# A change to a kernel

A Trainium2 kernel in Tile. Each change is traced through the code before it is run; then its result is given, and at the end why.

## The inputs

From the reference program:

~~~python
D_MODEL = 1024
BATCH = 1
SEQ = 512
DEPTH = 2
GRID_W = 64
CTX_LEN = 256
N_MIXERS = 2
N_CONV_LAYERS = (DEPTH + N_MIXERS - 1) // N_MIXERS
N_ATTN_LAYERS = DEPTH // N_MIXERS
HEAD_DIM = 128
N_HEADS = D_MODEL // HEAD_DIM
N_KV_HEADS = N_HEADS // 4
GQA_GROUP = N_HEADS // N_KV_HEADS
QKV_DIM = (N_HEADS + 2 * N_KV_HEADS) * HEAD_DIM
ROPE_THETA = 10000.0
ROPE_FREQS = HEAD_DIM // 4
Q_BLOCK = 128
D_FF = 2816
CONV_WIDTH = 3
N_SUBLAYERS = 3
N_MOD = 3
NORM_EPS = 1e-6
MACARON_WEIGHT = 0.5
kernel_name = "hybrid_conv_gqa_macaron_dit"
_drawn_inputs = setup_inputs
def setup_inputs(seed: int = 0) -> dict:
    key = jax.random.key(seed)
    ks = jax.random.split(key, 20)
    d, f = D_MODEL, D_FF
    nrm = jax.random.normal
    return {
        "x": nrm(ks[0], (BATCH, SEQ, d), jnp.float32),
        "c": nrm(ks[1], (BATCH, d), jnp.float32),
        "ctx": nrm(ks[2], (BATCH, CTX_LEN, d), jnp.float32),
        "c_ctx": nrm(ks[3], (d,), jnp.float32),
        "ada_w": nrm(ks[4], (DEPTH, d, N_SUBLAYERS * N_MOD * d), jnp.float32) * (0.5 * d ** -0.5),
        "ada_b": nrm(ks[5], (DEPTH, N_SUBLAYERS * N_MOD * d), jnp.float32) * 0.02,
        "norm_g": 1.0 + 0.02 * nrm(ks[6], (DEPTH, N_SUBLAYERS, d), jnp.float32),
        "final_g": 1.0 + 0.02 * nrm(ks[7], (d,), jnp.float32),
        "ffn_w_in": nrm(ks[8], (DEPTH, 2, d, 2 * f), jnp.float32) * d ** -0.5,
        "ffn_w_out": nrm(ks[9], (DEPTH, 2, f, d), jnp.float32) * f ** -0.5,
        "conv_w_in": nrm(ks[10], (N_CONV_LAYERS, d, 3 * d), jnp.float32) * d ** -0.5,
        "conv_w": nrm(ks[11], (N_CONV_LAYERS, CONV_WIDTH, d), jnp.float32) * CONV_WIDTH ** -0.5,
        "conv_w_out": nrm(ks[12], (N_CONV_LAYERS, d, d), jnp.float32) * d ** -0.5,
        "attn_w_qkv": nrm(ks[13], (N_ATTN_LAYERS, d, QKV_DIM), jnp.float32) * d ** -0.5,
        "attn_q_g": 1.0 + 0.02 * nrm(ks[14], (N_ATTN_LAYERS, HEAD_DIM), jnp.float32),
        "attn_k_g": 1.0 + 0.02 * nrm(ks[15], (N_ATTN_LAYERS, HEAD_DIM), jnp.float32),
        "attn_w_o": nrm(ks[16], (N_ATTN_LAYERS, N_HEADS * HEAD_DIM, d), jnp.float32) * (N_HEADS * HEAD_DIM) ** -0.5,
    }
def setup_inputs(seed=0):
    import zlib
    import numpy as np
    out = dict(_drawn_inputs(seed))
    spreads = {}
    factors = {'ctx': 5.278, 'norm_g': 4.064, 'final_g': 2.861, 'attn_q_g': 8.0, 'attn_k_g': 8.0}
    for name, (base, spread) in spreads.items():
        noise = np.random.default_rng([zlib.crc32(name.encode()), seed]).standard_normal(out[name].shape)
        drawn = base * np.exp(spread * noise) if base else spread * noise
        out[name] = __import__('jax').numpy.asarray(drawn.astype(out[name].dtype))
    for name, factor in factors.items():
        out[name] = (out[name] * factor).astype(out[name].dtype)
    return out
~~~

## The kernel

This version passes the check below. Parts that the changes do not touch are left out, as marked.

~~~python
import numpy as np
from contextlib import ExitStack, contextmanager
import concourse.bass as bass
import concourse.tile as tile
from concourse import mybir
from concourse._compat import with_exitstack
from concourse.masks import make_identity
F32 = mybir.dt.float32
F32R = mybir.dt.float32r
BF16 = mybir.dt.bfloat16
AF = mybir.ActivationFunctionType
ALU = mybir.AluOpType
AX = mybir.AxisListType
PSUM = bass.MemoryType.PSUM
P = 128
D = 1024
KC = D // P
F = 2816
FC = F // P
NL = 512
NX = 256
NT = NL + NX
NH = NT // 2
# ... lines 24 to 30 left out
FFN_PARTS = (2, 4, 4, 4, 4, 4)
LAST_PARTS = (3, 3, 4, 4, 4, 4)
FFN_DIRECT, CONV_DIRECT, BOOT_DIRECT, LAST_DIRECT = 2, 3, 3, 3
# ... lines 34 to 40 left out
BOTH = ((0, NL), (NL, NX))
HALVES = ((0, NL // 2), (NL // 2, NL // 2))
LAST = ((0, 384), (384, 128))
TOKENS = ((0, NH), (NH, NH))
# ... lines 45 to 51 left out
PRODUCTS = {"M1": ("A11", "B11", "A"), "M2": ("A12", "B21", "B"), "M3": ("S4", "B22", "C"), "M4": ("A22", "T4", "A"),
            "M5": ("S1", "T1", "C"), "M6": ("S2", "T2", "A"), "M7": ("S3", "T3", "A")}
T_SLOTS = {"B11": (0, 1), "B21": (2, 3), "B12": (4, 5), "T4": (4, 5), "T1": (6, 7), "B22": (8, 9), "T2": (10, 11), "T3": (12, 13)}
LAST_T_SLOTS = {**T_SLOTS, "T1": (12, 13), "T3": (6, 7)}
F_SLOTS = {(0, 0): 12, (1, 0): 13, (0, 1): 10, (1, 1): 11}
LAST_F_SLOTS = {**F_SLOTS, (0, 0): 6, (1, 0): 7}
# ... lines 58 to 60 left out
WARM = (26, 3, 6)
# ... lines 62 to 66 left out
def segments(off, n):
    out = []
    if off < NL:
        out.append((LAT, off, min(off + n, NL) - off))
    if off + n > NL:
        out.append((CTX, max(off, NL), off + n - max(off, NL)))
    return out
def product_order(count, parts, direct, boot=False):
    ends = {}
    at = 0
# ... lines 77 to 80 left out
    def done(c):
        if c in ends:
            order.append((ends[c], "out"))
# ... lines 84 to 93 left out
    for c in range(direct + 1, count):
        order += [(c, "M1"), (c, "M2"), (c - 1, "M7"), (c, "M5"), (c, "M6"), (c - 1, "M4")]
        if c == count - 1:
            order.append((c, "M7"))
        order.append((c - 1, "M3"))
        done(c - 1)
    order += [(count - 1, "M4"), (count - 1, "M3")]
    done(count - 1)
    return order
@with_exitstack
def backbone(ctx: ExitStack, tc: tile.TileContext, a: dict, out: bass.AP):
# ... lines 105 to 107 left out
    xp = ctx.enter_context(tc.tile_pool(name="xp", bufs=1))
    tmp = ctx.enter_context(tc.tile_pool(name="tmp", bufs=4))
    wp = ctx.enter_context(tc.tile_pool(name="wp", bufs=3))
# ... lines 111 to 121 left out
    def ptile(name, shape=(P, 512)):
        pool, tag = bank[name]
        return pool.tile(list(shape), F32, name=f"ps_{name}", tag=tag)
    packed = ctile("packed", [P, sum(n for _, n in VECTORS)])
    nc.sync.dma_start(packed, a["vectors"])
    vec, at = {}, 0
# ... lines 128 to 148 left out
    def slot(n, shape, name, dt=F32R):
        return xp.tile([P, *shape], dt, name=name, tag=f"T{n}")
# ... lines 151 to 156 left out
    def raw_add(src, shape, users):
        raws.append((src, shape, users))
# ... lines 159 to 163 left out
            t = wp.tile([P, D], F32, name=f"raw{n}", tag="raw", bufs=RAWS)[:, : u * k * P]
# ... lines 165 to 169 left out
    def raw_used(n):
        raw_tiles[n][1] -= 1
        if not raw_tiles[n][1]:
            raw_tiles.pop(n)
# ... lines 174 to 194 left out
    def w_fill(most=1 << 30):
        end = state["next"] + most
        while state["next"] < min(len(stream), end):
# ... lines 198 to 209 left out
            ready.append((where, dst))
# ... lines 211 to 215 left out
    def w_get(most=1 << 30):
# ... lines 217 to 220 left out
        taken.append(where)
# ... lines 222 to 230 left out
    def add_plain(raw, u, ks, where=None, event=None):
# ... lines 232 to 234 left out
        stream.append((event, where, ks.stop - ks.start, make))
# ... lines 236 to 241 left out
    def add_out(w, k0, npart, held=None, key="", events=(None, None), extra=None, event=None):
# ... lines 243 to 251 left out
    def add_products(key, sources, order, parts, direct, out_w, held, home=None):
        raw = {}
# ... lines 254 to 261 left out
        for c, m in order:
            if m == "first":
                for q in range(4):
                    for cc in range(direct):
                        stream.append((None, home(cc, q), 4, None))
# ... lines 267 to 282 left out
    def add_product(g, u, m):
# ... lines 284 to 308 left out
        stream.append((None, None, 4, make))
    ffn_order = {boot: product_order(FC, FFN_PARTS, BOOT_DIRECT if boot else FFN_DIRECT, boot) for boot in (False, True)}
    last_order = product_order(FC, LAST_PARTS, LAST_DIRECT)
# ... lines 312 to 315 left out
    def starts(parts):
        out = [0]
        for n in parts:
            out.append(out[-1] + n)
        return out
    def o_place(g, m):
        if g == 0:
            return None, "late" if m >= 4 else None
        if m < 4:
            return ("home", ("o", m)), "late"
# ... lines 326 to 328 left out
    def w_list():
        f0 = starts(LAST_PARTS)
# ... lines 331 to 337 left out
        ffn_products(0, 0, lambda c, q: ("home", ("late", 3 * q + c)) if 3 * q + c >= GRANULES else None)
# ... lines 339 to 354 left out
        add_products("f12", sources, last_order, LAST_PARTS, LAST_DIRECT, lambda p: (a["ffn_w_out"][3], f0[p], LAST_PARTS[p]), LAST_HELD)
# ... lines 356 to 360 left out
    def ada_setup(bp):
# ... lines 362 to 368 left out
        boot_tiles["sums"] = bp.tile([P, 4, 2], F32, name="ads", tag="ads")
# ... lines 370 to 376 left out
    def ada_direct(n, loaded):
        ps = ptile("B")
# ... lines 379 to 386 left out
        pt = ptile("S" if n == 4 else "B", (P, 4, P))
        for j in range(4):
            pe.transpose(pt[:, j, :], row[:, j * P : (j + 1) * P], boot_tiles["ident"])
        yield
        sums = boot_tiles["sums"]
        dve.tensor_reduce(out=sums, in_=pt.rearrange("p j (g c) -> p j c g", g=4)[:, :, :2, :], axis=AX.X, op=ALU.add)
        if n < 4:
            ks = slice(2 * n, 2 * n + 2)
            dve.tensor_tensor(out=mods[0][:, 0:2, ks, :], in0=sums.rearrange("p (m k) v -> p m k v", m=2), in1=ada_b[:, 0, 0:2, ks].unsqueeze(3).to_broadcast((P, 2, 2, 2)), op=ALU.add)
            dve.scalar_tensor_tensor(out=scl[:, ks, :], in0=mods[0][:, 1, ks, :], scalar=1.0, in1=norm_g[:, 0, 0, ks].unsqueeze(2).to_broadcast((P, 2, 2)), op0=ALU.add, op1=ALU.mult)
            if n == 3:
                ada_done.update((0, hm) for hm in range(4))
        else:
            ks = slice(4 * (n - 4), 4 * (n - 4) + 4)
            dve.tensor_tensor(out=mods[0][:, 2, ks, :], in0=sums, in1=ada_b[:, 0, 2, ks].unsqueeze(2).to_broadcast((P, 4, 2)), op=ALU.add)
# ... lines 402 to 404 left out
    def ada_next(n):
        if n < ahead["limit"]:
            i, m, k, c0 = ada_blocks[n]
            pool, tag = (tmp, "r") if ahead["key"] == "c01" else (ahead["pool"], "aw")
            w = ada_loaded[n] = pool.tile([P, HALF], F32, name=f"aw{i}_{m}_{k}_{c0}", tag=tag, bufs=ADA_DEPTH[ahead["key"]])
            nc.sync.dma_start(w, a["ada_t"][i, m, k, :, c0 : c0 + HALF])
    def ada_block(n, v, nv):
        while n not in ada_loaded:
            ada_next(ada_freed.pop(0))
# ... lines 414 to 419 left out
        if v == nv - 1:
            ada_loaded.pop(n)
            ada_freed.append(n + ADA_DEPTH[ahead["key"]])
            if k == KC - 1 and c0:
                ada_done.update({(i, 2 * m), (i, 2 * m + 1)})
# ... lines 425 to 433 left out
    def ada_list():
        vectors = [(i, m) for i in range(2) for m in range(9) if i or m > 2]
        t0 = 0
        for key, t1 in ADA_BY.items():
            first = len(ada_blocks)
            tasks = ada_tasks[key] = []
            for c0 in (0, HALF):
                if c0:
                    tasks += [lambda: rows_load(HALF)] + [rest] * 8 + [rows_silu] + [rest] * 3
                for i, m in vectors[t0:t1]:
                    nv = mod_groups(i, m)
                    for k in range(KC):
                        tasks += [lambda n=len(ada_blocks), v=v, nv=nv: ada_block(n, v, nv) for v in range(nv)]
                        ada_blocks.append((i, m, k, c0))
            ada_range[key] = first, len(ada_blocks)
            t0 = t1
    def bg_start(key, pool, slots):
        tasks = ada_tasks.pop(key, [])
        pace.update(tasks=tasks, steps=len(tasks), done=0, now=0, slots=slots, total=sum(slots.values()))
        if tasks:
            ahead.update(pool=pool, key=key, start=ada_range[key][0], limit=ada_range[key][1])
    def bg(at):
        while ada_freed:
            ada_next(ada_freed.pop(0))
# ... lines 458 to 466 left out
        pace["now"] += pace["slots"].get(at, 0)
        due = min(pace["steps"], -(-pace["steps"] * pace["now"] // pace["total"]))
# ... lines 469 to 492 left out
    def preload_ln_exp():
        tc.keep_in_program_order(act.preload_act_table_set(LN_EXP))
    def rsqrt(r, ps, rows, n, dim):
        y = tmp.tile([P, NL], F32, name="y", tag="t")[:rows, :n]
        act.activation(y, ps, AF.Ln, scale=1.0 / dim)
# ... lines 498 to 507 left out
    def rstd_of(th, tl, n, dim, r):
        ps = ptile("S")[:, :n]
        pe.matmul(ps, ones_r, th, start=True, stop=False)
        pe.matmul(ps, ones_r, tl, start=False, stop=True)
# ... lines 512 to 544 left out
    H_SLOTS = {"full": ((0, 1, 2, 3), (4, 5, 8, 9), 2, NT), "lat": ((0, 1, 2), (3, 6, 7), 3, NL)}
    def norm_steps(i, s, grp, rs, layout):
        off, n = grp
        his, los, per, width = H_SLOTS[layout]
        late = []
        def low():
            m, t = late.pop()
            shifted_low(hl[m][:, off : off + n], hh[m][:, off : off + n], i, s, grp, m, t)
        def step(m):
            if off == 0 and m % per == 0:
                h2 = slot(his[m // per], [per, width], f"h{m}")
                l2 = slot(los[m // per], [per, width], f"hl{m}")
                for q in range(min(per, KC - m)):
                    hh[m + q], hl[m + q] = h2[:, q, :], l2[:, q, :]
            t = scaled(grp, rs[0], m)
            shifted(hh[m][:, off : off + n], i, s, grp, m, t)
            if late:
                low()
            late.append((m, t))
            if m == KC - 1:
                low()
        return [lambda m=m: step(m) for m in range(KC)]
    lay = dict(n=NH, tokens=TOKENS, groups=BOTH, total=NT, T=T_SLOTS, F=F_SLOTS)
    T, full = {}, {}
    region = []
    def in_order():
        region.append(ExitStack())
        region[0].enter_context(tc.manual_schedule(engines=BOOT_ORDERED))
    def free_order():
        region.pop().close()
    def t_tiles(name):
        T[name] = [slot(n, [4, lay["n"]], f"t{name}{z}") for n, z in zip(lay["T"][name], "hl")]
    def t_split(name, src, ks):
        split(T[name][0][:, ks], T[name][1][:, ks], src[:, ks])
# ... lines 579 to 585 left out
    def opening(i, s):
        one, two = lay["tokens"]
# ... lines 588 to 590 left out
        def normed(half, tok, p):
            if p == 0:
                full[half, tok] = slot(lay["F"][half, tok], [4, lay["n"]], f"f{half}{tok}", F32)
            off, n = lay["tokens"][tok]
            m = 4 * half + PAIRS[p].start
            dve.tensor_tensor(out=full[half, tok][:, PAIRS[p]], in0=xs(slice(m, m + 2), off, n), in1=rs[lay["tokens"][tok]].unsqueeze(1).to_broadcast((P, 2, n)), op=ALU.mult)
        def modulated(half, tok, p, mode=None):
            off, n = lay["tokens"][tok]
            for k in range(PAIRS[p].start, PAIRS[p].stop):
                m = 4 * half + k
                for v, o, w in segments(off, n):
                    at = full[half, tok][:, k, o - off : o - off + w]
# ... lines 603 to 607 left out
        def parted(half, tok, p, which="both"):
# ... lines 609 to 611 left out
            hi, lo = T[name][0][:, PAIRS[p]], T[name][1][:, PAIRS[p]]
            src = full[half, tok][:, PAIRS[p]]
# ... lines 614 to 617 left out
        def entered(m, which):
            half, k = divmod(m, 4)
            at = full[half, 0][:, k]
            if k == 0 and which == "hi":
                t_tiles(f"B{half + 1}1")
            hi, lo = (t[:, k] for t in T[f"B{half + 1}1"])
# ... lines 624 to 628 left out
                act.activation(at, at, AF.Identity, scale=scale, bias=shift)
                act.activation(hi, at, AF.Copy)
            else:
                dve.tensor_tensor(out=lo, in0=at, in1=hi.bitcast(F32), op=ALU.subtract)
        def minus(o, x, y, p):
            dve.tensor_tensor(out=o[:, PAIRS[p]], in0=x[:, PAIRS[p]], in1=y[:, PAIRS[p]], op=ALU.subtract)
        def sums(which, p):
            if which == "T1":
                minus(full[0, 0], full[0, 1], full[0, 0], p)
            elif which == "T2":
# ... lines 639 to 649 stand in the diff
                t_tiles(which)
            t_split(which, full[which] if which in full else full[0, 0], PAIRS[p])
        def squares(tok, ms):
            for m in ms:
                sq_add(m, lay["tokens"][tok])
        def parts(tok):
            rs["parts", tok] = norm_parts(lay["tokens"][tok])
        def root(tok):
            rstd(lay["tokens"][tok], rs["parts", tok])
        def start():
            full.clear()
# ... lines 661 to 663 left out
        return dict(evict=evict, start=start, squares=squares, parts=parts, root=root, normed=normed, entered=entered, modulated=modulated, parted=parted, sums=sums, sum_parted=sum_parted)
    def mm3(ps, wh, wl, xh, xl, first, last, **kw):
        pe.matmul(ps, wh, xh, start=first, stop=False, **kw)
        pe.matmul(ps, wh, xl, start=False, stop=False, **kw)
        pe.matmul(ps, wl, xh, start=False, stop=last, **kw)
    def banks(grp, count, own=False):
        off, n = grp
        got = []
        tag = "A" if off == 0 else "B"
        if n > 256 or own:
            return [ptile(tag) for _ in range(count)]
        for c in range(0, count, 2):
            t = ptile(tag, (P, 2, 256))
# ... lines 677 to 686 stand in the diff
        off, n = grp
        up = list(zip(units, ps))
        order = [(k, q) for k in range(KC) for q in up] if interleave else [(k, q) for q in up for k in range(KC)]
        for q, (k, (unit, p)) in enumerate(order):
            hook = hooks.get(q, mid if 2 * q == len(order) else None)
            if hook:
                hook()
            wh, wl = unit[k // 4]
            mm3(p[:, :n], wh[:, k % 4, :], wl[:, k % 4, :], hh[k][:, off : off + n], hl[k][:, off : off + n], k == 0, k == KC - 1)
    def w_units(count):
        return [[w_get(), w_get()] for _ in range(count)]
    pending = []
    gates = []
    def settle():
        while pending:
            pending.pop(0)()
# ... lines 703 to 709 stand in the diff
                mm3(ps[u][:, :n], wh[:, f, :], wl[:, f, :], gh[f][:, off : off + n], gl[f][:, off : off + n], f == 0, f == npart - 1)
            if gates:
                gates.pop()()
            for m, p in zip(ms, ps):
                for v, o, w in segments(off, n):
                    x = xs(m, o, w)
                    dve.scalar_tensor_tensor(out=x, in0=p[:, o - off : o - off + w], scalar=gat[:, m, v : v + 1], in1=x, op0=ALU.mult, op1=ALU.add)
        held = []
        major = width == 3
        for m0 in range(0, KC, width):
            ms = range(m0, min(m0 + width, KC))
            units = [w_get() for _ in ms]
            if after:
                run(passes[0], ms, units, major)
                held.append((ms, units))
                for m in ms:
                    sq_add(m, passes[0])
                if m0 < KC // 2 <= m0 + width:
                    preload_ln_exp()
# ... lines 729 to 731 left out
            else:
                for grp in groups:
                    run(grp, ms, units, major)
                    major = False
                    yield
                w_done()
            major = False
        if after:
            in_order()
            steps = iter(after(passes[0], norm_parts(passes[0])))
# ... lines 742 to 744 left out
            for j in range(0, KC, n2):
                ms, units = zip(*flat[j : j + n2])
                run(passes[1], ms, units, False)
                for what, n in behind.get(j, ()):
                    if what == "norm":
                        for _ in range(n):
                            for step in [next(steps, None)]:
                                if step:
                                    step()
# ... lines 754 to 756 left out
            for step in steps:
                step()
            w_done()
            held_tiles.clear()
            pending.extend(after(passes[1], norm_parts(passes[1])))
# ... lines 762 to 765 left out
    def out_close(gh, gl, npart, op):
        one, two = lay["tokens"]
        def run(grp, ms, units, major=False):
            off, n = grp
            ps = out_banks(grp, len(ms))
            todo = [(f, u) for f in range(npart) for u in range(len(ms))] if major else [(f, u) for u in range(len(ms)) for f in range(npart)]
            for f, u in todo:
                wh, wl = units[u]
                mm3(ps[u][:, :n], wh[:, f, :], wl[:, f, :], gh[f][:, off : off + n], gl[f][:, off : off + n], f == 0, f == npart - 1)
            for m, p in zip(ms, ps):
                for v, o, w in segments(off, n):
                    x = xs(m, o, w)
                    dve.scalar_tensor_tensor(out=x, in0=p[:, o - off : o - off + w], scalar=gat[:, m, v : v + 1], in1=x, op0=ALU.mult, op1=ALU.add)
        in_order()
        held = []
        for m0 in range(0, KC, 3):
            ms = range(m0, min(m0 + 3, KC))
            units = [w_get(2) for _ in ms]
            run(one, ms, units, m0 == 0)
            held += zip(ms, units)
            op["squares"](0, ms)
            if m0 == 3:
                preload_ln_exp()
# ... lines 789 to 795 left out
        for m, unit in held:
            run(two, [m], [unit])
            for name, *args in behind.get(m, ()):
# ... lines 799 to 801 left out
    def attention_close(old, new, units, op):
        one, two = lay["tokens"]
# ... lines 804 to 810 left out
        for m in range(KC):
            fresh.append(w_get(0))
            add_heads(one, m, [(fresh[m], new)], out_banks(one, 1)[0])
# ... lines 814 to 818 left out
        for m in range(KC):
            unit, where = units[m]
            add_heads(two, m, [(unit, old), (fresh[m], new)], out_banks(two, 1)[0])
            taken.extend(where)
            w_done()
            for name, *args in behind.get(m, ()):
# ... lines 825 to 827 left out
    def add_heads(grp, m, sources, ps):
        off, n = grp
        todo = [(*unit, oh[f], ol[f], f) for unit, (oh, ol) in sources for f in range(4)]
        for q, (wh, wl, xh, xl, f) in enumerate(todo):
            mm3(ps[:, :n], wh[:, f, :], wl[:, f, :], xh[:, off : off + n], xl[:, off : off + n], q == 0, q == len(todo) - 1)
        if gates:
            gates.pop()()
        x = xs(m, off, n)
        dve.scalar_tensor_tensor(out=x, in0=ps[:, :n], scalar=gat[:, m, 0:1], in1=x, op0=ALU.mult, op1=ALU.add)
    OPENING = {(0, 0): [("squares", 1, [7])], (0, 2): [("parts", 1)], (2, 0): [("root", 1)],
               (2, 1): [("normed", 0, 1, 0), ("modulated", 0, 1, 0, "short"), ("parted", 0, 1, 0, "hi"), ("normed", 0, 1, 1)],
               (2, 2): [("modulated", 0, 1, 1, "short"), ("parted", 0, 1, 0, "lo"), ("parted", 0, 1, 1, "hi"), ("normed", 1, 1, 0)],
               (2, 3): [("modulated", 1, 1, 0, "short"), ("parted", 0, 1, 1, "lo"), ("parted", 1, 1, 0, "hi"), ("normed", 1, 1, 1)],
               (3, 0): [("modulated", 1, 1, 1, "short"), ("parted", 1, 1, 0, "lo"), ("parted", 1, 1, 1, "hi")],
# ... lines 842 to 848 stand in the diff
                    op[name](*args)
            return go
# ... lines 851 to 858 stand in the diff
        return hooks
    def out_phase(*args):
        for _ in out_steps(*args):
            pass
    def gated(gp, count, width, per, tags):
        got = []
        for z in "hl":
            chunks = []
            for f in range(0, count, per):
                t = gp.tile([P, per, width], F32R, name=f"g{z}{f}", tag=tags(z, f // per))
                chunks += [t[:, q, :] for q in range(per)]
            got.append(chunks)
        return got
    behind_outs = []
    def products(gp, key, order, parts, direct, chunk, straight, out_args, after, passes, hooks, hold):
        live = {}
        boot = hooks.get("boot")
        at = starts(parts)
        total = at[-1]
        pairs = [0]
        begin, end = 10 if key == "c01" else 12, 7 * (total - 2 - direct) - 1
        slots, count = {}, 0
        for c, m in order:
            if m == "out":
                if begin <= count <= end:
                    slots.update({(count, 1 + q): OUT_WEIGHT[q % 2] for q in range(6)})
            elif c >= direct:
                count += 1
                if begin <= count <= end:
                    slots[count, 0] = 1
        bg_start(key, stage["aw"], slots)
        traced_products = 0
        def first_half():
            grains = [[] for _ in range(direct)]
            for q in range(4):
                for c in range(direct):
                    grains[c].append(w_get(0))
            mark = taken[:]
            taken.clear()
            banks_of = [[ptile(t, (P, NH)) for t in "AC"] for _ in range(direct)]
# ... lines 899 to 904 left out
            def run_k(m, c):
                kh, k = divmod(m, 4)
                xh, xl = T[f"B{kh + 1}1"]
# ... lines 908 to 914 left out
            for c in range(direct):
                evictions.append(lambda c=c: straight(c, 0, banks_of[c]))
        def directly(n, c, m):
# ... lines 918 to 921 left out
            if kh not in st["taken"]:
                mark = len(taken)
                st[kh] = [w_get(0) for _ in range(2)]
                st["taken"][kh] = taken[mark:]
                del taken[mark:]
            if kh == 0:
                st["ps", half] = [ptile(t, (P, lay["n"])) for t in ("BS" if pairs[0] == (0 if boot else 3) else "AC")]
                pairs[0] += 1
            xh, xl = T[f"B{kh + 1}{half + 1}"]
            for k in range(4):
                for (wh, wl), ps in zip(st[kh], st["ps", half]):
                    mm3(ps, wh[:, k, :], wl[:, k, :], xh[:, k, :], xl[:, k, :], kh == 0 and k == 0, kh == 1 and k == 3)
                if (n, k) in hooks:
                    hooks[n, k]()
                if k == 2 and half:
                    w_fill(1)
            st["used"][kh] = st["used"].get(kh, 0) + 1
# ... lines 939 to 941 left out
            if kh == 1:
                evictions.append(lambda ps=st["ps", half]: straight(c, half, ps))
                if n not in hold:
                    evict()
        def product(c, m):
            st = live.setdefault(c, {})
            _, tname, tag = PRODUCTS[m]
            first = m in ("M1", "M2", "M5")
            if first:
                st[tag] = ptile(tag, (P, lay["n"]))
            ps = st[tag]
            wh, wl = w_get()
            th, tl = T[tname]
# ... lines 955 to 957 left out
            if c == total - 1:
                traced.add((key, m))
            if m == "M1":
                st["g1"] = qp.tile([P, lay["n"]], F32, name="g1", tag="g1", bufs=2)
# ... lines 962 to 964 left out
            elif m == "M5":
                st["c22"] = qp.tile([P, lay["n"]], F32, name="c22", tag="c22", bufs=2)
                act.activation(st["c22"], ps, AF.Copy)
            elif m == "M6":
                st["g2"] = qp.tile([P, lay["n"]], F32, name="g2", tag="g2", bufs=2)
# ... lines 970 to 976 left out
            else:
                dve.tensor_tensor(out=st["g2"], in0=ps, in1=st["g2"], op=ALU.add)
                chunk(c, "c12", st)
                live.pop(c)
        steps = [n for n, (c, m) in enumerate(order) if m != "out" and c < direct]
        for n, (c, m) in enumerate(order):
            if m == "out":
                last = c == len(parts) - 1
                if last and after == "final":
                    out_last(*out_args(c), gp)
                elif last and isinstance(after, dict):
                    out_close(*out_args(c), after)
                else:
                    steps_of = out_steps(lay["groups"], passes, *out_args(c), after if last else None, out_banks, 3)
                    for q, _ in enumerate(steps_of):
                        bg((traced_products, 1 + q))
                    if n in hooks:
                        hooks[n]()
# ... lines 995 to 1003 left out
            if n in hooks and m != "out":
                hooks[n]()
            if n == steps[-1]:
                free_order()
    def ffn(gp, i, s, after, passes, hooks, parts=FFN_PARTS, order=ffn_order[False], direct=FFN_DIRECT, hold=(1, 3)):
        st_g = {}
        at = starts(parts)
        part = {f: p for p in range(len(parts)) for f in range(at[p], at[p + 1])}
        key = f"f{i}{s}"
        def g_of(f):
            p = part[f]
            if p not in st_g:
                st_g[p] = gated(gp, parts[p], lay["total"], 2, lambda z, q: f"G{'hl'.index(z) * 2 + q}")
            return [x[f - at[p]] for x in st_g[p]]
        def chunk(f, what, st):
            if what == "c11":
                act.activation(st["g1"], st["g1"], AF.Silu)
            elif what == "c21":
# ... lines 1022 to 1024 left out
                split(gh[:, : lay["n"]], gl[:, : lay["n"]], g1)
            elif what == "c12":
# ... lines 1027 to 1032 left out
                split(gh[:, lay["n"] :], gl[:, lay["n"] :], g2)
        def straight(f, half, ps):
            if f == half == 0:
                gates.append(lambda: gate_vec(i, s, True))
            off, n = lay["tokens"][half]
            t = qp.tile([P, lay["n"]], F32, name="gd", tag="c22" if f == 2 else f"g{1 + half}", bufs=2)
# ... lines 1039 to 1049 left out
            else:
                behind_outs.append(lambda: list(parts_of_g()))
        def out_args(p):
            gh, gl = st_g.pop(p)
            return gh, gl, parts[p]
        products(gp, key, order, parts, direct, chunk, straight, out_args, after, passes, hooks, hold)
    def conv(gp, i, s, after, passes, hooks):
        st_z, us = {}, {}
        def z_of(j):
            p = j // 4
            if p not in st_z:
                st_z[p] = gated(gp, 4, NT, 2, lambda z, q: f"G{'hl'.index(z) * 2 + q}")
# ... lines 1062 to 1101 left out
        def straight(c, half, ps):
# ... lines 1103 to 1111 left out
            else:
                if half == 0:
                    gates.append(lambda: gate_vec(i, s, False))
                for j in range(2):
                    gate_out(j, half, ps[j])
        def out_args(p):
            zh, zl = st_z.pop(p)
            return zh, zl, 4
        with tc.tile_pool(name="conv", bufs=1) as cp:
            products(gp, "c01", conv_order, (6, 6), CONV_DIRECT, chunk, straight, out_args, after, passes, hooks, (1, 3))
    def attention(gp, i, s, after):
        isq = HD ** -0.5
        kh, kl = ([gp.tile([P, NT], F32R, name=f"k{z}{g}", tag=f"k{z}{g}") for g in range(KVH)] for z in "hl")
        vh, vl = ([gp.tile([P, 6, HD], F32R, name=f"v{z}{g}", tag=f"v{z}{g}") for g in range(KVH)] for z in "hl")
        rq = gp.tile([P, 4, HEADS], F32, name="rq", tag="rq")
        nrq = gp.tile([P, 4, HEADS], F32, name="nrq", tag="nrq")
        qf = []
        ident = gp.tile([P, P], F32, name="ident", tag="ident")
        make_identity(nc, ident)
        for u in range(2):
            homes["o", u] = lambda n, u=u: gp.tile([P, 2, D // 2], F32R, name=n, tag=f"wo{u}")
        for u, tags in ((2, ("kh0", "kl0")), (3, ("vh0", "vl0")), (4, ("th", "tl"))):
            homes["o", u] = lambda n, tags=tags: [gp.tile([P, D // 2], F32R, name=f"{n}{t}", tag=t) for t in tags]
        part_tiles[:] = (gp, "th"), (gp, "tl")
        with psum(B=2, S=1, Q=1), ExitStack() as core:
# ... lines 1137 to 1141 left out
            pq = ptile("Q")
# ... lines 1143 to 1166 left out
            def q_head(p, h):
                if h % 2 == 0:
                    pair = gp.tile([P, 2, NL], F32, name=f"qs{h}", tag=f"wo{h // 2 % 2}")
# ... lines 1170 to 1177 left out
                        pe.matmul(pq[32 * g : 32 * g + 32, :], pick[:, 1 - row : 33 - row], squares[4 * row + g], start=(row == 0), stop=(row == 1), tile_position=(0, 32 * g), skip_group_check=True)
                return post
            lat, cxt = BOTH
            heads = []
            def behind(n):
                work = {}
                def step(j):
                    if j:
                        work["post"]()
                    if j < n:
# ... lines 1188 to 1194 stand in the diff
                if not qf:
                    for q in range(0, HEADS, 3):
                        t = slot((6, 7, 10)[q // 3], [3, NL], f"qf{q}", F32)
                        qf.extend(t[:, c, :] for c in range(min(3, HEADS - q)))
                project(lat, unit, [p], hooks=behind(n))
                w_done()
                heads.append(lambda: q_head(p, h))
            def k_project(grp, n):
                ps = banks(grp, 2, own=(grp is lat))
                project(grp, wk, ps, interleave=(grp is lat), hooks=behind(n))
# ... lines 1205 to 1220 left out
            wv = [w_get() for _ in range(4)]
            def value_chunk(sc, count=0):
                post = heads.pop(0)() if count else None
                p = ptile("B", (P, 2, 256))[:, 0, :]
                ts = slice(sc * P, (sc + 1) * P)
                for k in range(KC):
                    if post and k == KC // 2:
                        post()
                        post = heads.pop(0)() if count > 1 else None
# ... lines 1230 to 1242 left out
            sums = tmp.tile([P, NL], F32, name="r8", tag="r", bufs=2)
            act.activation(sums, pq, AF.Copy)
            value_chunk(2)
            pt = ptile("S", (P, 4, P))
            for b in range(4):
                pe.transpose(pt[:, b, :], sums[:, b * P : (b + 1) * P], ident)
            each = tmp.tile([P, 4, HEADS], F32, name="each", tag="each", bufs=1)
            dve.tensor_scalar_add(each.rearrange("p b (c g) -> p b c g", g=4), pt.rearrange("p b (g c) -> p b c g", g=4)[:, :, :2, :], EPS * HD)
# ... lines 1251 to 1255 left out
            def o_tiles(g):
                got = []
                for n in ((4, 5, 8), (11, 12, 13))[g]:
                    t = slot(n, [3, NL], f"o{n}")
                    got += [t[:, c, :] for c in range(3)]
                return got[:4], got[4:8]
            early.close()
            bank["T"], bank["O"] = bank["B"], bank["Q"]
            cp = core.enter_context(tc.tile_pool(name="core", bufs=2))
            core.enter_context(psum(C=2))
            gates.append(lambda: gate_vec(i, s, False))
            st = {"turns": 0}
            def scores(h, blk):
                g = h // 4
                if blk == 0:
                    qh = tmp.tile([P, NL], F32R, name="qh", tag="r", bufs=2)
                    ql = gp.tile([P, NL], F32R, name="ql", tag=("th", "tl")[h % 2])
# ... lines 1273 to 1276 left out
                sc = ptile("C", (P, 1024))[:, :NT]
# ... lines 1278 to 1286 left out
                act.activation(pr, sc, AF.Exp, bias=sm[:, 1:2], scale=rq[:, blk, h : h + 1], accum_out=sm[:, 2:3])
                dve.reciprocal(sm[:, 3:4], sm[:, 2:3])
                if blk % 2:
                    act.activation(pr, pr, AF.Copy, scale=sm[:, 3:4])
                else:
                    dve.tensor_scalar_mul(pr, pr, sm[:, 3:4])
                return pr
            def turn(h, blk, pr):
                half, qq = divmod(blk, 2)
                if qq == 0:
                    st["p"] = [slot(2 * half + z, [6, 2 * P], f"p{z}") for z in range(2)]
# ... lines 1298 to 1304 stand in the diff
                    split(ph[:, *at], pl[:, *at], pt)
                return ph, pl
            def values(h, half, ph, pl):
                g = h // 4
                if half == 0:
                    st["po"] = ptile("O", (P, 2, 2 * P))
                    if h % 4 == 0:
                        st["o", g] = o_tiles(g)
                p = st["po"][:, half, :]
                oh, ol = st["o", g]
                for c in range(6):
# ... lines 1316 to 1321 left out
            def add_first(m):
                mark = len(taken)
                unit = w_get(0)
                units.append((unit, taken[mark:]))
                del taken[mark:]
                add_heads(HALVES[0], m, [(unit, st["o", 0])], ptile("A"))
# ... lines 1328 to 1330 left out
            ready.append(scores(*blocks[1]))
# ... lines 1332 to 1334 left out
            for n, (h, blk) in enumerate(blocks):
                if n + 2 < len(blocks):
                    ready.append(scores(*blocks[n + 2]))
                if n == 4:
                    traced.add("late")
                if n == 27:
                    traced.add("turned")
                if n == 16:
                    bank["A"] = bank["S"]
                if n in FILLS:
                    w_fill(1)
                p = turn(h, blk, ready[n])
                ready[n] = None
                next(work, None)
                if blk % 2:
                    work = values(h, blk // 2, *p)
                    if n > 16:
                        add_first((n - 17) // 2)
            for _ in work:
# ... lines 1354 to 1360 stand in the diff
        one, two = LAST
        held, roots = [], {}
        ones = gp.tile([P, P], F32, name="ones", tag="ones")
        eps = gp.tile([P, two[1]], F32, name="epsw", tag="epsw")
        dve.memset(ones, 1.0)
        dve.memset(eps, EPS * D / P)
        def run(grp, ms, units):
            off, n = grp
            if n > 256:
                ps = out_banks(grp, len(ms))
            else:
                pair = out_banks(grp, 1)[0].rearrange("p (u n) -> p u n", u=2)
                ps = [pair[:, u] for u in range(len(ms))]
            for (wh, wl), p in zip(units, ps):
                for f in range(npart):
                    mm3(p[:, :n], wh[:, f, :], wl[:, f, :], gh[f][:, off : off + n], gl[f][:, off : off + n], f == 0, f == npart - 1)
            for m, p in zip(ms, ps):
                x = xs(m, off, n)
                dve.scalar_tensor_tensor(out=x, in0=p[:, :n], scalar=gat[:, m, 0:1], in1=x, op0=ALU.mult, op1=ALU.add)
# ... lines 1380 to 1383 left out
        def scaled(grp, m, count, queue):
            off, n = grp
            x = x_all[:, m : m + count, off : off + n]
            dve.tensor_tensor(out=x, in0=x, in1=roots[grp].unsqueeze(1).to_broadcast((P, count, n)), op=ALU.mult)
            queue.dma_start(out[m : m + count, :, off : off + n].rearrange("m p n -> p m n"), x)
        for m0 in range(0, KC, 2):
            ms = range(m0, m0 + 2)
            units = [w_get() for _ in ms]
            held.append((ms, units))
            run(one, ms, units)
# ... lines 1394 to 1396 left out
            if m0 == 2:
                preload_ln_exp()
        in_order()
        parts = norm_parts(one)
        sums = ptile("S")[:, : two[1]]
        squares = {}
        def add_squares(ms):
            for m in ms:
                pe.matmul(sums, ones, squares[m], start=(m == 0), stop=False)
        for ms, units in held:
            run(two, ms, units)
            if ms[0] == 2:
                root = ptile("A")[:, : one[1]]
# ... lines 1410 to 1415 left out
            for m in ms:
                squares[m] = gp.tile([P, two[1]], F32, name="sq", tag="sq", bufs=4)
# ... lines 1418 to 1422 left out
        pe.matmul(sums, ones, eps, start=False, stop=True)
# ... lines 1424 to 1427 left out
        rsqrt(roots[two], sums, P, two[1], D)
# ... lines 1429 to 1433 left out
    def then(i, s, layout):
        def go(grp, parts):
# ... lines 1436 to 1440 left out
            return [lambda: rs.append(norm_rstd(grp, *parts))] + norm_steps(i, s, grp, rs, layout)
        return go
    with tc.tile_pool(name="apool", bufs=1) as apool, tc.tile_pool(name="g0", bufs=1) as gp, tc.tile_pool(name="qp", bufs=1) as qp, psum(A=3, B=1, C=3, S=1):
# ... lines 1444 to 1448 left out
        def run(steps, n=1):
            for _ in range(n):
                next(steps, None)
        @contextmanager
        def aw_pool():
            with tc.tile_pool(name="aw", bufs=1) as stage["aw"]:
                yield
        with tc.tile_pool(name="boot", bufs=1) as bp:
# ... lines 1457 to 1459 left out
            for n, make in ((8, lambda n: gp.tile([P, 2, D // 2], F32R, name=n, tag="G1")), (9, lambda n: gp.tile([P, 2, D // 2], F32R, name=n, tag="G3")),
                            (10, lambda n: slot(6, [2, D // 2], n)), (11, lambda n: slot(7, [2, D // 2], n))):
                homes["late", n] = make
            def three(n):
                return slot(n, [3, NL], f"ada{n}", F32)
            def three_g(q):
                return gp.tile([P, 3, NL], F32, name=f"adg{q}", tag=f"G{q}")
            def by_raws(n):
                return [(wp.tile([P, 2, NL], F32, name=f"adraw{n}", tag="raw", bufs=RAWS), k, k + 2) for k in range(0, KC, 2)]
# ... lines 1469 to 1471 left out
            pieces = []
            def piece(tiles):
                n = len(pieces)
                pieces.append(ada_direct(n, ada_load(n, tiles)))
# ... lines 1476 to 1493 left out
            for n in range(4 * BOOT_DIRECT):
                _, where, k, _ = stream[n]
                units.append(place(n, where, k))
                ready.append((where, units[n]))
                state["next"] += 1
                state["open"] += where is None
            def warm(n):
                idle = ptile("A", (P, 3, P))
                for _ in range(n):
                    pe.matmul(idle, ones_r, ones_r.unsqueeze(1).to_broadcast((P, 3, P)), start=True, stop=True)
            def parts_of_w(q, c):
# ... lines 1505 to 1518 stand in the diff
            run(pieces[0], 2)
            warm(WARM[2])
            def first_steps(run_k):
                def enter(m):
                    return [("entered", m, "hi"), ("entered", m, "lo")]
                behind = {0: [("w", 0, 0), *enter(0), ("w", 0, 1)], 1: [("w", 0, 2), *enter(1)], 2: [("normed", 0, 0, 1), ("w", 1, 0)], 3: [("vector", 1, 3), ("w", 1, 1)], 4: [("vector", 1, 1), ("w", 1, 2)],
                          5: [("vector", 1, 1), *enter(2)], 6: [("squares", 1, range(2))], 7: [*enter(3), ("normed", 1, 0, 0)], 8: [("w", 2, 0)],
                          9: [("vector", 2, 3), ("squares", 1, range(2, 4))], 10: [("vector", 2, 1), ("w", 2, 1)], 11: [("vector", 2, 1), *enter(4), ("squares", 1, range(4, 6))], 12: [("w", 2, 2), ("squares", 1, range(6, 8))],
                          13: [*enter(5), ("parts", 1)], 14: [("normed", 1, 0, 1)],
                          15: [("root", 1), ("vector", 3, 3), ("w", 3, 0)], 16: [("vector", 3, 1), ("w", 3, 1)], 17: [("vector", 3, 1), *enter(6)],
# ... lines 1529 to 1532 left out
                for n in range(KC * BOOT_DIRECT):
                    do(*behind.get(n, ()))()
                    run_k(*divmod(n, BOOT_DIRECT))
            def do(*items):
                def go():
                    for name, *args in items:
                        own[name](*args) if name in own else op[name](*args)
                return go
            own = {"vector": lambda n, m: run(pieces[n], m), "w": parts_of_w}
            hooks = {"boot": first_steps, (1, 1): do(("evict",)), (1, 3): do(("sums", "T1", 0)), (2, 0): do(("sums", "T1", 1)),
                     (3, 2): do(("vector", 5, 1)), (3, 3): do(("vector", 5, 2)), (4, 1): do(("vector", 5, 2)), (5, 1): do(("sums", "T3", 0), ("sums", "T3", 1)),
                     6: do(("sum_parted", "T1", 0), ("sum_parted", "T1", 1), ("sums", "T2", 0), ("sums", "T2", 1)),
                     7: do(("sum_parted", "T2", 0), ("sum_parted", "T2", 1)),
                     9: do(("sums", "T4", 0), ("sums", "T4", 1), ("sum_parted", "T3", 0), ("sum_parted", "T3", 1), ("sum_parted", "T4", 0), ("sum_parted", "T4", 1))}
            op1 = opening(0, 1)
            with aw_pool():
                ffn(gp, 0, 0, op1, TOKENS, hooks, order=ffn_order[True], direct=BOOT_DIRECT, hold=(0,))
        op2 = opening(0, 2)
        with aw_pool():
            conv(gp, 0, 1, op2, TOKENS, opening_hooks(op1, 12))
        op3 = opening(1, 0)
        with aw_pool():
            ffn(gp, 0, 2, op3, TOKENS, opening_hooks(op2, 8))
        with aw_pool():
            ffn(gp, 1, 0, then(1, 1, "full"), BOTH, opening_hooks(op3, 8))
        assert not ada_tasks
    with tc.tile_pool(name="sums", bufs=1) as sp, ExitStack() as stage["banks"]:
        stage["ssq"] = lambda: sp.tile([P, NT], F32, name="ssq", tag="ssq")
        op4 = opening(1, 2)
# ... lines 1562 to 1568 stand in the diff
    col = (t % GRID_W).astype(np.float32)
    inv = (np.float32(ROPE_THETA) ** (-np.arange(NF, dtype=np.float32) / np.float32(NF))).astype(np.float32)
    c = np.empty((P, NL), np.float32)
    s = np.empty((P, NL), np.float32)
    for ax, pos in enumerate((row, col)):
        ang = inv[:, None] * pos[None, :]
        for half in range(2):
            sl = slice(64 * half + 32 * ax, 64 * half + 32 * ax + 32)
            c[sl] = np.cos(ang)
            s[sl] = np.sin(ang) if half else -np.sin(ang)
    return c, s
def _layout(i):
# ... lines 1581 to 1585 left out
    xt = np.concatenate([arr("x")[0], arr("ctx")[0]], axis=0).T
    o["x"] = xt.reshape(KC, P, NT)
    o["cvec"] = np.stack([vec(arr("c")[0]).T, vec(arr("c_ctx")).T], axis=-1)
# ... lines 1589 to 1596 left out
    o["final_g"] = vec(arr("final_g")).T
# ... lines 1598 to 1613 left out
    o["vectors"] = np.concatenate([o.pop(n).reshape(P, -1) for n, _ in VECTORS], axis=1)
    return {k: np.ascontiguousarray(v, dtype=np.float32) for k, v in o.items()}
def kernel(**inputs):
# ... lines 1617 to 1628 left out
    got = r.results[0]["out_0"]
    return np.ascontiguousarray(got.reshape(D, NL).T)[None]
~~~

## The check

Each version is built for the chip and then run in the instruction-level simulator with its race detector on. The run must end, and the outputs must be finite and agree with the reference within bounds. A version can fail by a data race, a semaphore race, a deadlock, NaN or inf, wrong values, a read of memory that it has not written, or a refusal by the build. The simulator fills memory that was never written with NaN and refuses most reads of bytes that still belong to an earlier tile. Tile gives a tile its slot at its first write; tiles of one tag take their slots in the order in which the code first writes them, while other ready work may be reordered; a deadlock over slots is found when the kernel is built.

## Change 1, to the kernel above

~~~diff
--- before.py
+++ after.py
@@ -639,11 +639,11 @@
                 minus(full[0, 0], full[1, 1], full[0, 0], p)
             elif which == "T3":
                 if p == 0:
-                    full["T3"] = gp.tile([P, 4, lay["n"]], F32, name="fT3", tag="G1")
+                    full["T3"] = gp.tile([P, 4, lay["n"]], F32, name="fT3", tag=lay.get("T3", "G1"))
                 minus(full["T3"], full[1, 1], full[0, 1], p)
             else:
                 if p == 0:
-                    full["T4"] = gp.tile([P, 4, lay["n"]], F32, name="fT4", tag="G3")
+                    full["T4"] = gp.tile([P, 4, lay["n"]], F32, name="fT4", tag=lay.get("T4", "G3"))
                 minus(full["T4"], full[1, 0], full[0, 0], p)
         def sum_parted(which, p):
             if p == 0:
@@ -677,10 +677,10 @@
             got += [t[:, 0, :], t[:, 1, :]][: count - c]
         return got
     out_turn = [0]
-    def out_banks(grp, count):
+    def out_banks(grp, count, opens=False):
         got = []
-        for _ in range(count):
-            got.append(ptile("CA"[out_turn[0] % 2]))
+        for n in range(count):
+            got.append(ptile("CAA"[n] if opens else "CA"[out_turn[0] % 2]))
             out_turn[0] += 1
         return got
     def project(grp, units, ps, interleave=False, mid=None, hooks={}):
@@ -703,7 +703,7 @@
     def out_steps(groups, passes, gh, gl, npart, after, alloc, width):
         def run(grp, ms, units, major):
             off, n = grp
-            ps = alloc(grp, len(ms))
+            ps = alloc(grp, len(ms), major and not after)
             todo = [(f, u) for f in range(npart) for u in range(len(ms))] if major else [(f, u) for u in range(len(ms)) for f in range(npart)]
             for f, u in todo:
                 wh, wl = units[u]
@@ -842,7 +842,7 @@
                (3, 1): [("parted", 1, 1, 1, "lo")], (4, 1): [("evict",)], (4, 2): [("sums", "T1", 0)], (4, 3): [("sums", "T1", 1)], (5, 0): [("sum_parted", "T1", 0)],
                (5, 1): [("sum_parted", "T1", 1)], (5, 3): [("sums", "T2", 0)], (6, 0): [("sums", "T2", 1)], (6, 2): [("sums", "T3", 0), ("sums", "T3", 1)]}
     LAST_MOVED = {(2, 0): (1, 0), (2, 1): (1, 1), (2, 2): (1, 2), (2, 3): (1, 3), (3, 0): (2, 0), (3, 1): (2, 1)}
-    def opening_hooks(op, count, moved={}):
+    def opening_hooks(op, count, moved={}, late=False):
         def do(items):
             def go():
                 for name, *args in items:
@@ -851,8 +851,14 @@
         hooks = {moved.get(at, at): do(items) for at, items in OPENING.items()}
         if count > 8:
             hooks[7, 0], hooks[7, 2] = do([("sum_parted", "T2", 0)]), do([("sum_parted", "T2", 1)])
-            hooks[8, 0] = do([("sums", "T4", 0), ("sums", "T4", 1), ("sum_parted", "T3", 0), ("sum_parted", "T3", 1)])
-            hooks[9, 1] = do([("sum_parted", "T4", 0), ("sum_parted", "T4", 1)])
+            if late:
+                hooks.pop((6, 2))
+                hooks[8, 1], hooks[9, 1], hooks[10, 1], hooks[11, 1] = (do([item]) for item in (("sums", "T3", 0), ("sums", "T3", 1), ("sums", "T4", 0), ("sums", "T4", 1)))
+                hooks[12] = do([("sum_parted", "T3", 0), ("sum_parted", "T3", 1)])
+                hooks[13] = do([("sum_parted", "T4", 0), ("sum_parted", "T4", 1)])
+            else:
+                hooks[8, 0] = do([("sums", "T4", 0), ("sums", "T4", 1), ("sum_parted", "T3", 0), ("sum_parted", "T3", 1)])
+                hooks[9, 1] = do([("sum_parted", "T4", 0), ("sum_parted", "T4", 1)])
         else:
             hooks[8] = do([("sum_parted", "T2", 0), ("sum_parted", "T2", 1)])
             hooks[10] = do([("sums", "T4", 0), ("sums", "T4", 1), ("sum_parted", "T3", 0), ("sum_parted", "T3", 1), ("sum_parted", "T4", 0), ("sum_parted", "T4", 1)])
@@ -1188,7 +1194,7 @@
                         work["post"] = heads.pop(0)()
                 if n:
                     step(0)
-                return {3 * j + 2 * (n == 1): lambda j=j: step(j) for j in range(1, n + 1)}
+                return {3 * j + 4 * (n == 1): lambda j=j: step(j) for j in range(1, n + 1)}
             def q_project(h, n, tag="A"):
                 p = ptile(tag)
                 unit = w_units(1)
@@ -1298,7 +1304,7 @@
                 ph, pl = st["p"]
                 for c0 in (0, 3):
                     st["turns"] += 1
-                    pt = ptile("T" if h >= 4 or st["turns"] % 3 else "S", (P, 4, P))[:, :3, :]
+                    pt = ptile("T" if h >= 4 or st["turns"] % 3 != 2 else "S", (P, 4, P))[:, :3, :]
                     for c in range(3):
                         pe.transpose(pt[:, c, :], pr[:, (c0 + c) * P : (c0 + c + 1) * P], ident)
                     at = slice(c0, c0 + 3), slice(qq * P, (qq + 1) * P)
@@ -1354,7 +1360,7 @@
                 pass
             traced.add("heads")
         part_tiles[:] = (tmp, "t"), (tmp, "t")
-        lay.update(n=NL // 2, tokens=HALVES, groups=((0, NL),), total=NL, T=LAST_T_SLOTS, F=LAST_F_SLOTS)
+        lay.update(n=NL // 2, tokens=HALVES, groups=((0, NL),), total=NL, T=LAST_T_SLOTS, F=LAST_F_SLOTS, T3="fT3", T4="fT4")
         stage["banks"].enter_context(psum(A=3, B=1, C=3, S=1))
         attention_close(st["o", 0], st["o", 1], units, after)
     def out_last(gh, gl, npart, gp):
@@ -1505,14 +1511,12 @@
                 hi, lo = units[BOOT_DIRECT * q + c]
                 split(hi, lo, pairs[q][:, 2 * c : 2 * c + 2, :].rearrange("p u (k c) -> p (u k) c", c=P))
             warm(WARM[0])
+            preload_ln_exp()
             op["squares"](0, range(KC))
-            preload_ln_exp()
             op["parts"](0)
             op["root"](0)
             warm(WARM[1])
-            run(pieces[0], 1)
-            warm(WARM[1])
-            run(pieces[0], 1)
+            run(pieces[0], 2)
             warm(WARM[1])
             run(pieces[0], 1)
             op["normed"](0, 0, 0)
@@ -1562,7 +1566,7 @@
         with tc.tile_pool(name="g1", bufs=1) as gp:
             attention(gp, 1, 1, op4)
         with tc.tile_pool(name="g2", bufs=1) as gp, tc.tile_pool(name="q2", bufs=1) as qp, tc.tile_pool(name="aw2", bufs=1) as stage["aw"]:
-            ffn(gp, 1, 2, "final", None, opening_hooks(op4, 12, LAST_MOVED), LAST_PARTS, last_order, LAST_DIRECT)
+            ffn(gp, 1, 2, "final", None, opening_hooks(op4, 12, LAST_MOVED, True), LAST_PARTS, last_order, LAST_DIRECT)
 def _rope_tables():
     t = np.arange(NL)
     row = (t // GRID_W).astype(np.float32)
~~~

### Trace

1. The diff, in order.
   - `sums`: tags of fT3 and fT4 become `lay.get("T3", "G1")` and `lay.get("T4", "G3")`; pool `gp`.
   - `out_banks`: a new `opens` picks PSUM tags from "CAA". `out_steps.run` passes `major and not after` as the third argument of `alloc`.
   - `opening_hooks`: a new `late` flag drops hook (6, 2), puts the T3/T4 differences at (8,1), (9,1), (10,1), (11,1), and their splits at 12 and 13.
   - `behind`: the hook key for n == 1 goes from 5 to 7.
   - `turn`: tag S is taken on turns with remainder 2 instead of 0.
   - `lay.update` gains T3="fT3", T4="fT4".
   - Boot: the table preload moves ahead of the squares; one `warm` goes and two `run(pieces[0], 1)` merge.
   - The last `ffn` passes `late=True`.

2. fT3/fT4 space. The late form runs only in the last ffn, where `gp` is pool g2 and `lay["n"]` is 256. Each tile is 4 x 256 x 4 = 4 KiB, so the growth is 8 KiB per partition. Visible g2 tags: G0 to G3 at 2 x 512 x 4 = 4 KiB (16), fT3/fT4 (8), ones and epsw (1), sq (2); q2 has g1, g2, c22 at two of 1 KiB (6). That is about 33 KiB. The attention stage in the same place holds k and v (24), wo0/wo1 (8), th/tl (4), ident (0.5), more than that, besides its core pool. Before `lay.update` runs, `get` returns the old tags. No space problem is visible.

3. `out_banks` with `opens`. In `products`, `after if last else None` makes `not after` True for every part but the last, and `major` is True only on the first group of m0 = 0. Three units take C, A, A; "CAA"[n] stays within 0..2. Is there an A bank for each? A has 3 slots. After `done(c - 1)` chunk c holds one A and one C, and chunk c-1's tiles have had their last product and are read out. One live A plus two is three. The out tiles are released by `dve.scalar_tensor_tensor`, which follows their own matmuls and needs nothing from chunk c. For the direct chunks, `("evict",)` at (4,1) and the per-step `evict()` come before any out. Later triples alternate as before, since `out_turn` still rises by 3. A left-out caller through `out_phase` with another `alloc` cannot be judged. Nothing fails in the printed lines.

4. `behind`, n == 1. The key is 3 + 4 = 7. `project` with one unit enumerates `order` of length 8, q = 0..7, so `hooks.get(7)` fires before the last product, and `work["post"]()` still runs exactly once. For n = 2 the keys stay 3 and 6.

5. `turn`. With h < 4 the turns run 1 to 32 (two per block, 16 blocks); S is taken on 2, 5, ..., 32, each read out by `split(ph..., pl..., pt)`. `bank["A"] = bank["S"]` comes at n == 16, and `add_first` needs n > 16. The last S tile, turn 32 at n = 15, has its reader traced before the next S user. Closed.

6. Boot. `run(pieces[0], 2)` advances the generator as far as the two single runs did; the removed `warm(WARM[1])` only wrote an idle A tile. The preload changes the active table set earlier; which engine squares is left out, and the Trainium skill's activation page has cheap functions in every set. No value changes.

7. Late hooks: do they fire? LAST_DIRECT is 3, so twelve direct steps are expected at n = 0..11; `opening_hooks(..., 12, ...)` agrees. `hooks.pop((6, 2))` finds its key, as LAST_MOVED does not move it. (8,1) to (11,1) are looked up in `directly` by `(n, k) in hooks`; 12 and 13 by `if n in hooks`. T3 and T4 are read by M7 and M4 of chunk 3, which come after chunk 3's M1, M2, M5 and M6; the lines of that prologue are left out, but the count-8 form splits T3/T4 after item 10, two items past its first product, so 12 and 13 look early enough.

8. Slots of T3 and T4 tiles. LAST_T_SLOTS puts T3 at (6, 7), where LAST_F_SLOTS has full[0,0] and full[1,0]. Their last readers are the T4 differences at (10,1) and (11,1), traced before the T3 split at 12. T4 at (4, 5) replaces B12 after the direct steps have ended. Both are in order.

9. Slots of what the T3 difference reads. `minus(full["T3"], full[1, 1], full[0, 1], p)` reads full[0,1] in slot 10 and full[1,1] in slot 11: LAST_F_SLOTS keeps `(0, 1): 10, (1, 1): 11`. Which tile takes 10 and 11 next? T_SLOTS has `"T2": (10, 11)`, and LAST_T_SLOTS overrides only T1 and T3. So `sum_parted("T2", 0)` calls `t_tiles`, and its split makes the first write to new tiles in T10 and T11. `xp` has `bufs=1`.

10. When does each occur? The T2 split stays at `hooks[7, 0], hooks[7, 2]`, above the `if late`. The old T3 difference ran at (6, 2), before it, so full[0,1] and full[1,1] were dead by (7, 0). Now trips run: (5,3), (6,0) T2 difference; (7,0), (7,2) T2 split into 10/11; (8,1) and (9,1) T3 difference, pairs 0 and 1, reading the old tiles in 10/11. The T2 tile's first write needs full[0,1]'s release, and the release needs every accessor, two of which now come later in the code.

11. Could the scheduler hoist the T3 difference? Its inputs are ready early and fT3 is a fresh tag, so with free ordering it could. But the direct steps lie inside `tc.manual_schedule(engines=BOOT_ORDERED)`: `free_order()` is called only at `n == steps[-1]`, step 11, so the region is open at 7, 8 and 9. The contents of BOOT_ORDERED are left out; hooks this finely placed for DVE work suggest that the Vector engine is among them. Then DVE reaches the T2 part of its split at (7,0), which waits for slot 10 or 11 (directly, or through the hi half if that is written elsewhere), while the T3 differences that would free them stand behind it on the same queue. That is a cycle. The data would not be corrupted: slot release is enforced, so the wait never ends.

12. Weighing. All other hunks close; the least visible are any `alloc` callers left out. The one fault is the T3 difference moved past the T2 split that reuses slots 10 and 11, with a build-time slot deadlock as the forecast. It hangs on DVE being in the ordered set; were DVE free, hoisting could let the version pass.

Verdict before the run: it deadlocks (chance of passing: 17 in 100).

### Result

The version deadlocked.

~~~text
DeadlockException: Deadlock detected!
Tile raw259_20625 (needed by I-20626, InstDMACopy from kernel.py::167) is waiting for a slot of tag 'raw' of pool 'wp' (bufs=5); all of that tag's slots are held by raw254_19930, raw255_20157, raw256_20198, raw257_20301, raw258_20332.
Tile tT2h_20604 (needed by I-20606, InstActivation from kernel.py::152) is waiting for a slot of tag 'T10' of pool 'xp' (bufs=1); all of that tag's slots are held by f01_20399.
If the tiles on a line above must be live at the same time, raise bufs= for their tag or give some of them another tag.
  line 1630, in kernel: with _tile.TileContext(nc) as tc, tc.manual_schedule(engines=ORDERED):
~~~

## Trying a fix

Steps 9 to 11 found this: tile tT2h_20604 waits for tag 'T10' (bufs=1), held by f01_20399, which the T3 differences at (8, 1) and (9, 1) still read. The raw259_20625 wait is likely downstream. Both T3 pairs need hooks before (7, 0).

~~~diff
--- before.py
+++ after.py
@@ -853,6 +853,5 @@
             hooks[7, 0], hooks[7, 2] = do([("sum_parted", "T2", 0)]), do([("sum_parted", "T2", 1)])
             if late:
-                hooks.pop((6, 2))
-                hooks[8, 1], hooks[9, 1], hooks[10, 1], hooks[11, 1] = (do([item]) for item in (("sums", "T3", 0), ("sums", "T3", 1), ("sums", "T4", 0), ("sums", "T4", 1)))
+                hooks[6, 2], hooks[6, 3], hooks[10, 1], hooks[11, 1] = (do([item]) for item in (("sums", "T3", 0), ("sums", "T3", 1), ("sums", "T4", 0), ("sums", "T4", 1)))
                 hooks[12] = do([("sum_parted", "T3", 0), ("sum_parted", "T3", 1)])
                 hooks[13] = do([("sum_parted", "T4", 0), ("sum_parted", "T4", 1)])
~~~

Both T3 pairs now finish reading slots 10 and 11 before the T2 split writes them. The separate fT3 tile keeps the result until its split at 12, and the T4 differences stay late. Key (6, 3) collides with no printed hook. No space is added. Slots 6 and 7 are still freed at (11, 1) before the T3 split. The remaining risk is a fault in left-out lines that the deadlock hid, such as another caller of alloc; it looks small. Chance of passing: 88 in 100.

The patched version passed the check.

The pass confirms that both T3 differences, traced at (6, 2) and (6, 3), free slots 10 and 11 in time; the patched version was not run on a chip. The patch cures the fault for the check. It gives up the late place of the T3 differences and keeps the late T4 ones. "Both T3 pairs need hooks before (7, 0)" holds only with the T2 split left there; delaying that split is another place to mend, untested. No run tested the other hunks alone.

## Why change 1 failed

A tile's slot is released only after all its accessors, and a `bufs=1` tag has no second slot, so the old tile's last read must not be held in program order behind the next tile's first write, or behind work that waits for it. The rule comes from Tile's release rule and the code's slot tables. Before the change, `(6, 2): [("sums", "T3", 0), ("sums", "T3", 1)]`, traced ahead of the T2 split, protected these lines.

On a chip. The build stops while the instructions are being ordered, so no program exists and nothing reaches a chip.

The trace in hindsight. Steps 9 and 10 decided it, and they hold. Step 11 rested on a guess about the left-out BOOT_ORDERED; the message shows the waiter to be an Activation, the "through the hi half" branch that the step allowed. The result shows that the T3 differences were not hoisted out of the way; that they stood behind T2's low-half subtraction on an ordered Vector queue stays likely.

Step 7's prologue was left out, and step 3 feared unseen `alloc` callers. The patched version keeps the `alloc` change and the splits at 12 and 13, and passes, which settles both for the check. The stalled `raw` tiles were not foreseen.

To carry over. When a hook that reads an old tile is moved later, look up that tile's slot tag in the tables of that phase and find the later tile that needs its slot: the next one of the tag with `bufs=1`; with more, one that comes while all of that tag's other slots are held. Check that the moved read is not held in program order behind that tile's first write, or behind work that waits for it.
